# A change to a kernel

A Trainium2 kernel in raw Bass. Each change is traced through the code before it is run; then its result is given, and at the end why.

## The inputs

From the reference program:

~~~python
D_MODEL = 1024
BATCH = 1
SEQ = 256
DEPTH = 1
HEAD_DIM = 64
N_Q_HEADS = D_MODEL // HEAD_DIM
N_KV_HEADS = N_Q_HEADS // 4
Q_PER_KV = N_Q_HEADS // N_KV_HEADS
ATTN_WIDTH = N_Q_HEADS * HEAD_DIM
KV_WIDTH = N_KV_HEADS * HEAD_DIM
WINDOW = 128
ATTN_BLOCK = 128
ROPE_THETA = 10000.0
CONV_WIDTH = D_MODEL
CONV_KERNEL = 3
N_BRANCH = 2
IN_WIDTH = ATTN_WIDTH + 2 * KV_WIDTH + 3 * CONV_WIDTH + N_BRANCH * D_MODEL
N_EXPERTS = 32
TOP_K = 4
D_FF = D_MODEL
SWIGLU_LIMIT = 7.0
SWIGLU_ALPHA = 1.702
MOE_BLOCK = 128
RMS_EPS = 1e-5
kernel_name = "hybrid_swa_shortconv_moe_block"
_drawn_inputs = setup_inputs
def setup_inputs(seed: int = 0) -> dict:
    key = jax.random.key(seed)
    ks = jax.random.split(key, 20)
    f32 = jnp.float32
    nrm = lambda k, shape, s: jax.random.normal(k, shape, f32) * s
    L = DEPTH
    return {
        "x": nrm(ks[0], (BATCH, SEQ, D_MODEL), 1.0),
        "g_mix": 1.0 + nrm(ks[1], (L, D_MODEL), 0.02),
        "w_in": nrm(ks[2], (L, D_MODEL, IN_WIDTH), D_MODEL ** -0.5),
        "b_in": nrm(ks[3], (L, IN_WIDTH), 0.02),
        "sinks": nrm(ks[4], (L, N_Q_HEADS), 0.5),
        "w_conv": nrm(ks[5], (L, CONV_KERNEL, CONV_WIDTH), CONV_KERNEL ** -0.5),
        "w_attn_o": nrm(ks[6], (L, ATTN_WIDTH, D_MODEL), ATTN_WIDTH ** -0.5),
        "w_conv_o": nrm(ks[7], (L, CONV_WIDTH, D_MODEL), CONV_WIDTH ** -0.5),
        "w_out": nrm(ks[8], (L, D_MODEL, D_MODEL), D_MODEL ** -0.5),
        "g_ffn": 1.0 + nrm(ks[9], (L, D_MODEL), 0.02),
        "w_router": nrm(ks[10], (L, D_MODEL, N_EXPERTS), D_MODEL ** -0.5),
        "b_router": nrm(ks[11], (L, N_EXPERTS), 0.01),
        "w_gate": nrm(ks[12], (L, N_EXPERTS, D_MODEL, D_FF), D_MODEL ** -0.5),
        "b_gate": nrm(ks[13], (L, N_EXPERTS, D_FF), 0.02),
        "w_up": nrm(ks[14], (L, N_EXPERTS, D_MODEL, D_FF), D_MODEL ** -0.5),
        "b_up": nrm(ks[15], (L, N_EXPERTS, D_FF), 0.02),
        "w_down": nrm(ks[16], (L, N_EXPERTS, D_FF, D_MODEL), D_FF ** -0.5),
        "b_down": nrm(ks[17], (L, N_EXPERTS, D_MODEL), 0.02),
        "g_final": 1.0 + nrm(ks[18], (D_MODEL,), 0.02),
    }
def setup_inputs(seed=0):
    import zlib
    import numpy as np
    out = dict(_drawn_inputs(seed))
    spreads = {}
    factors = {'sinks': 4.911, 'b_gate': 6.776, 'b_up': 8.0, 'b_down': 6.53, 'g_final': 2.902}
    for name, (base, spread) in spreads.items():
        noise = np.random.default_rng([zlib.crc32(name.encode()), seed]).standard_normal(out[name].shape)
        drawn = base * np.exp(spread * noise) if base else spread * noise
        out[name] = __import__('jax').numpy.asarray(drawn.astype(out[name].dtype))
    for name, factor in factors.items():
        out[name] = (out[name] * factor).astype(out[name].dtype)
    return out
~~~

## The kernel

This version passes the check below. Parts that the changes do not touch are left out, as marked.

~~~python
from contextlib import ExitStack
import concourse.bass as bass
import numpy as np
from concourse import mybir
F32 = mybir.dt.float32
F32R = mybir.dt.float32r
BF16 = mybir.dt.bfloat16
I32 = mybir.dt.int32
U32 = mybir.dt.uint32
ALU = mybir.AluOpType
ACT = mybir.ActivationFunctionType
AX = mybir.AxisListType
P = 128
D = 1024
KB = D // P
T = 256
TT = T // P
HD = 64
NQ = D // HD
NKV = NQ // 4
NE = 32
TOPK = 4
EPS = 1e-5
LIMIT, ALPHA = 7.0, 1.702
CW = 64
CAP = 64
NJ = T * TOPK // CAP - 1
NK = T // CAP - 1
NEVER = 999.0
MASKED = -3.0e38
PW = 256
BQ = D // 4
NIN = 6 * NKV + 2
NP1 = NIN + 12
RING1 = 3
RUN = 4
RUNS = KB // RUN
RING = 36 // RUN
AREAS = RUN // 2
PHYS = [5, 2, 3, 4, 1, 0, 6, 7, 8]
EARLY = 4
EP = 3 * RUNS
UNROLL = 3
MID = NE // UNROLL // 2
HALVED = (EP - 1, RING, NE * EP - 3, NE * EP - 1)
SSQ0 = 2 + 2 * NKV
RSTD0 = 3
WARM, KEEP_WARM = 4, 2
assert EP * UNROLL % RING == 0 and NE % UNROLL == 2
C_ID, C_COL, C_FIRST = 0, 128, 136
C_TRI, C_ONE, C_M0, C_M1 = 136, 264, 392, 520
C_IOTA = 776
C_COS, C_SIN = 840, 1096
C_UP = 1352
C_SEL = 1416
C_W = 1448
def shape_constants():
    c = np.zeros((P, C_W), np.float32)
    p = np.arange(P)
    c[:, C_ID:C_ID + P] = np.eye(P)
    c[:, C_TRI:C_TRI + P] = p[:, None] < p[None, :]
    c[:, C_ONE:C_ONE + P] = 1.0
    c[:, C_M0:C_M0 + P] = np.where(p[None, :] <= p[:, None], 0.0, MASKED)
    dist = p[:, None] + P - np.arange(2 * P)[None, :]
    c[:, C_M1:C_M1 + 2 * P] = np.where((dist >= 0) & (dist < P), 0.0, MASKED)
    c[:, C_IOTA:C_IOTA + CW] = np.where(np.arange(CW) < CAP, np.arange(CW) - NEVER, -5 * T - NEVER)
    half = HD // 2
# ... lines 68 to 77 left out
    def __init__(self, eng, sem):
        self.eng, self.sem, self.n, self.base = eng, sem, 0, 0
    def link(self, ins):
        ins.then_inc(self.sem, 1)
        self.n += 1
        self.eng.wait_ge(self.sem, self.base + self.n)
    def begin_loop(self, i, per_turn):
        self.at, self.per_turn, self.before = self.n, per_turn, self.base
        self.base = self.before + i * per_turn
    def end_loop(self, turns):
        assert self.n - self.at == self.per_turn, (self.n - self.at, self.per_turn)
        self.base = self.before
        self.n = self.at + self.per_turn * turns
def hybrid_block(nc, A, out):
    ctx = ExitStack()
    with ctx:
        def sb(name, shape, dt=F32):
            return ctx.enter_context(nc.sbuf_tensor(name, shape, dt))
        def sem(name):
            return ctx.enter_context(nc.semaphore(name))
# ... lines 98 to 116 left out
        G = sb("G", [P, TT, CW], BF16)
        tri16 = sb("tri16", [P, 2 * P], BF16)
        pos = sb("pos", [P, TT, NE + 1])
        wgt = sb("wgt", [P, TT, NE + 1])
        Mf = sb("Mf", [P, TT, NE])
        Mb = sb("Mb", [P, TT, NE], BF16)
        cnt = sb("cnt", [P, NE])
        novt = sb("novt", [P, 1], I32)
        psum = ctx.enter_context(nc.psum_tensor("psum", [P, 8, 512], F32))
        def slot(s):
            return ring[:, s // AREAS, (s % AREAS) * KB * PW:(s % AREAS + 1) * KB * PW]
        def parts(name, at, shape):
            return nc.alloc_sbuf_tensor_at(name, shape, F32R, offset=at)
        def at_slot(s):
            return ring_at + s * KB * PW * 4
        normed_at, mt_at = at_slot(16), at_slot(17)
        normed = nc.alloc_sbuf_tensor_at("normed", [P, TT, D], F32, offset=normed_at)
        mt = nc.alloc_sbuf_tensor_at("mt", [P, KB, T], F32, offset=mt_at)
        hH, hL = parts("hH", at_slot(4), [P, KB, T]), parts("hL", at_slot(5), [P, KB, T])
        zH, zL = parts("zH", at_slot(6), [P, KB, T]), parts("zL", at_slot(7), [P, KB, T])
        aH, aL = parts("aH", at_slot(8), [P, KB, T]), parts("aL", at_slot(9), [P, KB, T])
        w2 = parts("w2", at_slot(12), [P, 2, 2, 2, KB, P])
        wH, wL = w2[:, :, 0], w2[:, :, 1]
        mH, mL = parts("mH", mt_at, [P, KB, T]), parts("mL", normed_at, [P, KB, T])
        ga = mt
        gc = normed.rearrange("p t (k c) -> p (t k) c", c=T)
        kz = slot(3).rearrange("p (g h t) -> p g h t", g=NKV, h=2)
        h2k = h2b.rearrange("p a t (k i) -> p a (t k) i", k=KB)
        kd = kz.rearrange("p g h t -> p (g h) t")
        kcur = kd[:, 2 * NKV - 1, :]
        ph1 = nc.alloc_sbuf_tensor_at("ph1", [P, 3072], F32, offset=ph1_at)
        kT = ph1[:, 0:512].rearrange("p (b t) -> p b t", b=2)
        V = ph1[:, 512:1024].rearrange("p (a c) -> p a c", a=TT)
        vcur = ph1[:, 1024:1152].rearrange("p (a c) -> p a c", a=TT)
        q = ph1[:, 1152:1664].rearrange("p (b t) -> p b t", b=2)
        sm = work[:, 0:1536]
        pT = work[:, 1536:3072].rearrange("p (n q) -> p n q", q=P)
        raw = work[:, 3072:3584].rearrange("p (b t) -> p b t", b=2)
        swp = work[:, 3584:4096].rearrange("p (b t) -> p b t", b=2)
# ... lines 156 to 161 left out
        S = work[:, 256:512]
# ... lines 163 to 193 left out
        ident, tri, ones = cst[:, C_ID:C_ID + P], cst[:, C_TRI:C_TRI + P], cst[:, C_ONE:C_ONE + P]
        iota = cst[:, C_IOTA:C_IOTA + CW]
        count_up = cst[:, C_UP:C_UP + CW]
        g1T, bT, wcT, g2T = parT[:, 0:8], parT[:, 8:60], parT[:, 60:84], parT[:, 84:92]
        piece_full = [sem(f"piece_full{s}") for s in range(RING1)]
        slot_full = [sem(f"slot_full{s}") for s in range(RING)]
        weights_used = sem("weights_used")
        half_full, half_used = [sem(f"half_full{p}") for p in HALVED], sem("half_used")
        x_in = [sem(f"x_in{t}") for t in range(TT)]
        par_in, cst_in, rest_in, small_in = sem("par_in"), sem("cst_in"), sem("rest_in"), sem("small_in")
        seed_ready = sem("seed_ready")
        picked, pick_ready = sem("picked"), sem("pick_ready")
        bias_in, bias_cut, bias_rest, bias_out = sem("bias_in"), sem("bias_cut"), sem("bias_rest"), sem("bias_out")
        dve_step, act_step, pool_step = sem("dve_step"), sem("act_step"), sem("pool_step")
        ssq_ready, ms_ready, rstd_ready, normed_ready = (sem("ssq_ready"), sem("ms_ready"), sem("rstd_ready"),
                                                         sem("normed_ready"))
        par_turned, par_ready, x_turned, hT_ready = sem("par_turned"), sem("par_ready"), sem("x_turned"), sem("hT_ready")
        blocks_done = sem("blocks_done")
        wH_ready, first_high = sem("wH_ready"), sem("first_high")
        wL0_ready, wL1_ready = sem("wL0_ready"), sem("wL1_ready")
        hH_ready, zH_ready, zL_ready, aH_ready = sem("hH_ready"), sem("zH_ready"), sem("zL_ready"), sem("aH_ready")
        msum_ready, mH_ready = sem("msum_ready"), sem("mH_ready")
        raw_ready, kz_ready, kcur_ready = sem("raw_ready"), sem("kz_ready"), sem("kcur_ready")
        rotated = sem("rotated")
        bank6_read = sem("bank6_read")
        cc_ready, u_ready, vcur_ready = sem("cc_ready"), sem("u_ready"), sem("vcur_ready")
        z_ready, gates_ready = sem("z_ready"), sem("gates_ready")
        scores_ready, max_ready, p_ready, exp_ready = (sem("scores_ready"), sem("max_ready"), sem("p_ready"),
                                                       sem("exp_ready"))
        pT_turned, pT_ready, o_ready = sem("pT_turned"), sem("pT_ready"), sem("o_ready")
        branch_read, merged_ready, x1_ready = sem("branch_read"), sem("merged_ready"), sem("x1_ready")
        x1_turned, xT_ready, logits_ready = sem("x1_turned"), sem("xT_ready"), sem("logits_ready")
        xg_ready, high_ready, rest_ready, mid_ready, low_ready = (sem("xg_ready"), sem("high_ready"), sem("rest_ready"),
                                                                  sem("mid_ready"), sem("low_ready"))
        Gr_ready, slot_r_done, slot_r_ready = sem("Gr_ready"), sem("slot_r_done"), sem("slot_r_ready")
        shifted_ready, topexp_ready, M_ready, ranks_ready = (sem("shifted_ready"), sem("topexp_ready"),
                                                             sem("M_ready"), sem("ranks_ready"))
# ... lines 231 to 241 left out
        def pieces(w):
            return w.rearrange("(k p) n -> p k n", p=P)
# ... lines 244 to 246 left out
        KCOL, VCOL = D // PW, D // PW + 1
        first = (D + 512) // PW
        CB, CC, CX, GA, GC = (first + 4 * n for n in range(5))
        body_cols = [0, CC, CX, CB, GA, GC]
        def phys(r):
            return PHYS[r]
        block = ctx.enter_context(nc.Block())
        @block.sync
        def _(sp):
            def load1(s, src):
                sp.dma_start(slot(s).rearrange("p (k n) -> p k n", k=KB), src).then_inc(piece_full[s], 16)
            for t in range(TT):
                sp.dma_start(xres[:, t, :], A["x"][0, t * P:(t + 1) * P, :]).then_inc(x_in[t], 16)
# ... lines 260 to 267 left out
            def load_run(e, p, r):
                s = phys(p % RING)
                src = experts[r // RUNS][bass.ds(e, 1), :, r % RUNS, :, :]
                sp.dma_start(ring[:, s, :], src.rearrange("a p r n -> p (a r n)")).then_inc(slot_full[s], 16)
            def load_halves(e, p, r, wait):
                s = phys(p % RING)
                src = experts[r // RUNS][e:e + 1, :, r % RUNS, :, :]
                for h, at in enumerate((slice(0, RUN // 2), slice(RUN // 2, RUN))):
                    wait(h)
                    sp.dma_start(ring[:, s, h * RUN * D // 2:(h + 1) * RUN * D // 2],
                                 src[:, :, at, :].rearrange("a p r n -> p (a r n)"),
                                 ).then_inc((half_full[HALVED.index(p)], slot_full[s])[h], 16)
            def slot_split(n):
                sp.wait_ge(wL0_ready, n + (1 - RING1))
                sp.wait_ge(wL1_ready, n + (1 - RING1))
            ahead = [(0, 1), (0, 2), (0, 3), (0, 4), (0, 5), (1, 0)]
            with sp.Fori(0, NKV - 1) as i:
# ... lines 285 to 287 left out
            def place_bias(part):
                if part < 2:
                    sp.wait_ge(bias_cut, part + 1)
                else:
                    sp.wait_ge(bias_rest, 2)
                for quarter in range(4):
                    sp.dma_start(bias3[(2 - part) * NE:(3 - part) * NE, :, quarter * BQ:(quarter + 1) * BQ],
                                 bcut[quarter:P:4, part, :, :]).then_inc(bias_out, 16)
# ... lines 296 to 299 left out
            for nth, src in enumerate(tail):
                if n == NP1 - 2:
                    sp.wait_ge(blocks_done, 2 * (NIN + 2 * NKV - 1))
                    load_run(0, 2, 2)
                if n == NP1 - 1:
                    sp.wait_ge(blocks_done, 2 * (NIN + 2 * NKV))
                    load_run(0, 3, 3)
                if nth == 1:
# ... lines 308 to 319 left out
                if n == NIN + 5:
                    sp.wait_ge(blocks_done, 2 * NIN)
                    load_run(0, 1, 1)
            def load_expert(e, c, wait):
                for r in range(EP):
                    if isinstance(e, int) and e * EP + r in HALVED:
                        load_halves(e, e * EP + r, r, lambda h: wait(r, h))
                    elif wait(r, phys((c * EP + r) % RING)):
                        load_run(e, c * EP + r, r)
            def expert_turn(it, first):
                for c in range(UNROLL):
                    def wait(r, s):
# ... lines 332 to 342 left out
                        else:
                            for area in range(s * AREAS, (s + 1) * AREAS):
                                if area < RING1:
                                    slot_split(max(n for n in range(NP1) if n % RING1 == area) + RING1)
                                elif area == RING1:
                                    sp.wait_ge(blocks_done, 2 * NIN)
                                else:
                                    sp.wait_ge(blocks_done, 2 * (NP1 - 1 if area < 14 else NP1))
                        return True
                    load_expert(it * UNROLL + c, c, wait)
# ... lines 353 to 376 left out
        @block.tensor
        def _(pe):
            def bank(b, lo=0, n=512):
                return psum[:, b, lo:lo + n]
            def project_T(b, n, par, src, between=None):
                high, low = src
                for m in range(2):
                    if m and between is not None:
                        between()
                    pe.wait_ge(wH_ready, n * 2 + (m + 1))
                    for k in range(KB):
                        for x in (low, high):
                            pe.matmul(bank(b, m * T, T), wH[:, par, m, k, :], x[:, k, :], start=(k == 0 and x is low),
                                      stop=False)
                    pe.wait_ge((wL0_ready, wL1_ready)[m], n + 1)
                    for k in range(KB):
                        mm = pe.matmul(bank(b, m * T, T), wL[:, par, m, k, :], high[:, k, :], start=False, stop=(k == KB - 1))
                    mm.then_inc(blocks_done, 1)
            def project(b, n, par, src, between=None, late=None):
                high, low = src
                pe.wait_ge(wH_ready, n * 2 + 2)
                def block(t, ks):
                    for k, x, w in [(k, x, wH) for k in ks for x in (low, high)] + [(k, high, wL) for k in ks]:
                        if True:
                            if w is wL and k == ks[0] and t == 0:
                                pe.wait_ge(wL0_ready, n + 1)
                                pe.wait_ge(wL1_ready, n + 1)
                            mm = pe.matmul(bank(b[t], t * PW, PW).rearrange("p (m n) -> p m n", m=2),
                                           x[:, k, t * P:(t + 1) * P], w[:, par, :, k, :],
                                           start=(k == 0 and x is low), stop=(k == KB - 1 and w is wL))
                    return mm
                if late is not None:
                    for t in range(TT):
                        block(t, range(KB - 2))
                    late()
                for t in range(TT):
                    if t and between is not None:
                        between()
                    mm = block(t, range(KB) if late is None else range(KB - 2, KB))
                mm.then_inc(blocks_done, 2)
            def turn_normed(done):
                for t in range(TT):
                    pe.wait_ge(normed_ready, t + 1)
                    for k in range(KB):
                        tr = pe.transpose(bank(3 + k // 2, (k % 2) * T + t * P, P), normed[:, t, k * P:(k + 1) * P], ident)
                        if t == TT - 1 and k % 2:
                            tr.then_inc(done, 1)
            def project_first(banks, src):
                high, low = src
                for k in range(KB):
# ... lines 427 to 432 left out
                for m in range(2):
                    pe.wait_ge((wL0_ready, wL1_ready)[m], 1)
                    for k in range(KB):
                        mm = pe.matmul(bank(banks[m], 0, T), wL[:, 0, m, k, :], high[:, k, :], start=False, stop=(k == KB - 1))
                    mm.then_inc(blocks_done, 1)
            pe.wait_ge(kz_ready, 1)
            for n in range(WARM):
# ... lines 440 to 450 left out
            with pe.Fori(0, NKV) as i:
                project_T(2, i * 6 + 2, 0, (hH, hL))
                project_T(0, i * 6 + 3, 1, (hH, hL))
                def scores():
                    pe.wait_ge(rotated, i + 2)
                    pe.wait_ge(kcur_ready, i + 1)
                    for m in range(2):
# ... lines 458 to 461 left out
                    for m in range(2):
                        for h in range(2):
                            a = slice(64 * h, 64 * h + 64)
                            mm = pe.matmul(bank(4 + h, m * T, T), q[a, m, P:2 * P], kcur[a, :], start=True,
                                           stop=True, tile_position=(64 * h, 0))
                    mm.then_inc(scores_ready, 1)
                project_T(1, i * 6 + 4, 0, (hH, hL), scores)
                pe.wait_ge(raw_ready, i + 2)
# ... lines 470 to 479 left out
                project_T(1, i * 6 + 7, 1, (hH, hL))
                pe.wait_ge(vcur_ready, i + 1)
                pe.wait_ge(pT_ready, i * 2 + 2)
                pe.wait_ge(bank6_read, i + 1)
                o = psum[:, 6, :].rearrange("p (m t s) -> p m t s", m=2, t=TT)
                for h in range(2):
                    pe.matmul(o[64 * h:64 * h + 64, :, 0, :], vcur[:, 0, :], pT[:, 2 * h:2 * h + 2, :], start=True, stop=True,
                              tile_position=(0, 64 * h))
                for kb in range(2):
                    for h in range(2):
                        mm = pe.matmul(o[64 * h:64 * h + 64, :, 1, :], vcur[:, kb, :],
                                       pT[:, 4 + 4 * h + kb:4 + 4 * h + kb + 3:2, :], start=(kb == 0), stop=(kb == 1),
                                       tile_position=(0, 64 * h))
                mm.then_inc(o_ready, 1)
                pe.wait_ge(z_ready, i + 1)
                pe.wait_ge(gates_ready, i * 2 + 2)
            n = NIN
            for i in range(NKV):
                for src in ((zH, zL), (aH, aL)):
                    if n >= NIN + 3:
                        pe.wait_ge(branch_read, n - NIN - 2)
                    if i == 0 and src[0] is zH:
                        pe.wait_ge(zL_ready, NKV)
                    elif i == 0:
                        pe.wait_ge(bank6_read, NKV + 1)
                    project_T(n % 3, n, n % 2, src)
                    n += 1
            def turn_x1(i):
                pe.wait_ge(x1_ready, i + 1)
                if i == 3:
                    pe.wait_ge(xT_ready, 1)
                for k in range(2):
                    for t in range(TT):
                        at = i * PW + k * P
                        tr = pe.transpose(bank(3 + i % 3, k * T + t * P, P), xres[:, t, at:at + P], ident)
                tr.then_inc(x1_turned, 1)
            def route(i):
                pe.wait_ge(xT_ready, i + 1)
                for k in range(2 * i, 2 * i + 2):
                    for t in range(TT):
                        mm = pe.matmul(bank(7 - t, 0, NE), xT[:, k, t * P:(t + 1) * P], wr[:, k, :],
                                       start=(k == 0), stop=(k == KB - 1))
                if i == NKV - 1:
                    mm.then_inc(logits_ready, 1)
            pe.wait_ge(merged_ready, NKV - 1)
            for i in range(NKV):
                if i == 3:
                    pe.wait_ge(x1_ready, 1)
                project((n % 3, 5 if i == 0 else n % 3), n, n % 2, (mH, mL), None if i == 0 else lambda: turn_x1(i - 1),
                        (lambda: pe.wait_ge(merged_ready, NKV)) if i == 0 else None)
                n += 1
                if i >= 1:
# ... lines 532 to 540 left out
            pe.matmul(bank(7, 128, NE), one16, Mb[:, 0, :], start=True, stop=False)
            pe.matmul(bank(7, 128, NE), one16, Mb[:, 1, :], start=False, stop=True).then_inc(ranks_ready, 1)
            pe.matmul(bank(2), ident, cst[:, 0:512], start=True, stop=True)
            def gather(nth, between=None):
                pe.wait_ge(G_ready, nth + 1)
                for k in range(KB):
                    if k == KB // 2 and between is not None:
                        between()
                    for t in range(TT):
                        for part in range(3):
                            mm = pe.matmul(bank(6, k * CW, CW), h2b[:, part, t, k * P:(k + 1) * P], G[:, t, :],
                                           start=(t == 0 and part == 0), stop=(t == TT - 1 and part == 2))
                mm.then_inc(gathered, 1)
            def spread_r(nth, b=7):
                pe.wait_ge(Gr_ready, nth + 1)
                for t in range(TT):
                    mm = pe.matmul(bank(b, 256, CW), ones, Gr[:, t, :], start=(t == 0), stop=(t == TT - 1))
                mm.then_inc(slot_r_done, 1)
            def wide(b, src, first_p, uses, bias_of, base=None, between=None):
                if bias_of is not None:
                    for h in range(2):
                        pe.matmul(psum[64 * h:64 * h + 64, b, :], chosen[:, :], bias3[:, bias_of, h * 512:(h + 1) * 512],
                                  start=True, stop=False, tile_position=(0, 64 * h))
                for run in range(RUNS):
# ... lines 565 to 576 left out
                    for k2 in range(RUN):
# ... lines 578 to 584 left out
                        if base == 0 and p == 0 and k2 == RUN // 2 - 1:
                            mm.then_inc(half_used, 1)
                    mm.then_inc(weights_used, 1)
            def scatter(nth, chunk, fresh=False):
                pe.wait_ge(ysb_ready, chunk)
                pe.wait_ge(S_ready, chunk)
                for t in range(TT):
                    for h in range(2):
                        pe.matmul(bank(2 * t + h), S[64 * h:64 * h + 64, t * P:(t + 1) * P],
                                  ysb[64 * h:64 * h + 64, :], start=fresh, stop=False, skip_group_check=True,
                                  tile_position=(64 * h, 0)).then_inc(scattered, 1)
            def turn_weights(j):
                pe.wait_ge(Gw_ready, j + 1)
                for t in range(TT):
                    tr = pe.transpose(bank(4, t * P, P), Gw[:, t, :, :].rearrange("p h c -> p (h c)"), ident)
                tr.then_inc(S_turned, 1)
            def turn_act(j):
                pe.wait_ge(act_ready, j + 1)
                for b in range(4):
                    tr = pe.transpose(bank(5, b * P, P), act_runs[:, b // RUN, :, b % RUN], ident)
                tr.then_inc(act_turned, 1)
            def turn_wgt():
                pe.wait_ge(wgt_ready, 1)
                for t in range(TT):
                    tr = pe.transpose(bank(3, t * P, P)[0:NE], wgt[:, t, 0:NE], ident)
                tr.then_inc(wT_turned, 1)
            def spread_down_bias():
                pe.wait_ge(bdn_in, 16)
                pe.wait_ge(x1_ready, NKV)
                for t in range(TT):
                    for h in range(2):
                        pe.matmul(bank(2 * t + h), ident, xres[:, t, h * 512:(h + 1) * 512], start=False, stop=False,
                                  skip_group_check=True)
                        pe.matmul(bank(2 * t + h), wT[:, t * P:(t + 1) * P], bdn[:, h * 512:(h + 1) * 512], start=False,
                                  stop=False, skip_group_check=True).then_inc(scattered, 1)
            def at(j, n):
                return isinstance(j, int) and j == n
# ... lines 622 to 652 left out
            def uses_in(it):
                return lambda p: it * (16 * UNROLL * EP // RING) + 16 * (p // RING + 1)
            def group(it):
                for c in range(UNROLL):
                    expert(it * UNROLL + c, c, uses_in(it))
# ... lines 658 to 694 left out
            with pe.If(nov > 0):
# ... lines 696 to 698 left out
                for t in range(TT):
                    mm = pe.matmul(psum[0:NE, 6, 256:257], Mf[:, t, :], cst[:, C_ONE:C_ONE + 1], start=(t == 0),
                                   stop=(t == TT - 1))
                mm.then_inc(ov_pe, 1)
                pe.wait_ge(ov_dve, 1)
                pe.matmul(psum[0:NE, 6, 300:301], tri[0:NE, 0:NE], ovn, start=True, stop=True).then_inc(ov_pe, 1)
                pe.wait_ge(ov_dve, 2)
                pe.matmul(psum[0:1, 6, 320:320 + NJ], cst[0:NE, C_COL:C_COL + 1], ovE, start=True, stop=True)
                for t in range(TT):
                    pe.matmul(bank(6, 352 + t * NJ, NJ), wT[:, t * P:(t + 1) * P], ovE, start=True, stop=True)
                for t in range(TT):
                    pe.matmul(bank(6, 352 + (2 + t) * NJ, NJ), posT[:, t * P:(t + 1) * P], ovE, start=True, stop=False)
                    mm = pe.matmul(bank(6, 352 + (2 + t) * NJ, NJ), ones[0:NE, :], ovK, start=False, stop=True)
                mm.then_inc(ov_pe, 1)
                with pe.Fori(0, nov) as j:
                    def uses(p):
                        return j * 16 + 16 * ((NE * EP - 1 - p) // RING + 2)
# ... lines 716 to 727 left out
        def _(act_e):
# ... lines 729 to 733 left out
            def square_sums(col):
                for t in range(TT):
                    nc.scalar.activation(normed[:, t, :], xres[:, t, :], ACT.Square,
                                         accum_out=small[:, col + t:col + t + 1]).then_inc(ssq_ready, 1)
            def split_high(n, s, uses, par, fresh=False, rise=1):
                act_e.wait_ge(piece_full[s], uses)
                for m in range(2):
                    if not fresh:
                        act_e.wait_ge(blocks_done, n * 2 + (m - 3))
                    nc.scalar.copy(wH[:, par, m, :, :],
                                   slot(s).rearrange("p (k n) -> p k n", k=KB)[:, :, m * P:(m + 1) * P],
                                   ).then_inc(wH_ready, rise if m == 0 else 1)
            def split_high_in_turn(i, c):
                split_high(i * 6 + (2 + c), (2 + c) % RING1, i * 32 + 16 * ((2 + c) // RING1 + 1), c % 2)
# ... lines 748 to 760 left out
            split_high(2, 2, 16, 0)
            act_e.wait_ge(blocks_done, 2)
            for b in range(2):
                ins = nc.scalar.activation(raw[:, b, :], psum[:, (7, 1)[b], 0:T], ACT.Identity,
# ... lines 765 to 767 left out
            act_e.wait_ge(kz_ready, 1)
            act_e.wait_ge(rotated, 1)
            for odd in range(2):
                for h in range(2):
                    nc.scalar.copy(kd[64 * h:64 * h + 64, odd:NKV:2, :], kT[64 * odd:64 * odd + 64, :, :]).then_inc(kz_ready, 1)
            with act_e.Fori(0, NKV) as i:
                act_e.wait_ge(blocks_done, i * 12 + 6)
                act_e.wait_ge(rotated, i + 1)
                for b in range(2):
                    ins = nc.scalar.activation(raw[:, b, :], psum[:, 2, b * T:(b + 1) * T], ACT.Identity,
                                               bias=bT[:, bass.ds(i * 2 + b, 1)])
                ins.then_inc(raw_ready, 1)
                split_high_in_turn(i, 2)
                act_e.wait_ge(blocks_done, i * 12 + 8)
                for b in range(2):
                    ins = nc.scalar.activation(ccs[:, b, :], psum[:, 0, b * T:(b + 1) * T], ACT.Identity,
# ... lines 784 to 797 left out
                act_e.wait_ge(z_ready, i + 1)
                nc.scalar.copy(zH[:, bass.ds(i * 2, 2), :], ycv).then_inc(zH_ready, 1)
                for which, b, col, due in ((ga, 0, GA, 7), (gc, 1, GC, 8)):
                    act_e.wait_ge(blocks_done, i * 12 + 2 * due)
                    for m in range(2):
                        ins = nc.scalar.activation(which[:, bass.ds(i * 2 + m, 1), :].rearrange("p a t -> p (a t)"),
                                                   psum[:, b, m * T:(m + 1) * T], ACT.Sigmoid,
                                                   bias=bT[:, bass.ds(i * 2 + (2 * col + m), 1)])
                    ins.then_inc(gates_ready, 1)
                    if which is ga:
                        split_high_in_turn(i, 6)
                        act_e.wait_ge(pT_turned, i + 1)
                        nc.scalar.copy(pT[:, 0:4, :].rearrange("p n q -> p (n q)"), psum[:, 3, :]).then_inc(pT_ready, 1)
                        nc.scalar.copy(pT[:, 4:12, :].rearrange("p n q -> p (n q)"),
                                       psum[:, 4:6, :].rearrange("p b n -> p (b n)")).then_inc(pT_ready, 1)
                act_e.wait_ge(o_ready, i + 1)
                nc.scalar.copy(aH[:, bass.ds(i * 2, 2), :].rearrange("p m t -> p (m t)"),
                               psum[:, 6, :]).then_inc(aH_ready, 1)
                act_e.wait_ge(u_ready, i + 1)
                split_high_in_turn(i, 7)
            for n in range(NIN, NIN + 2 * NKV):
                if n in (NIN + 2, NIN + 4):
                    part = (n - NIN - 2) // 2
                    if part == 0:
                        act_e.wait_ge(bias_in, 16 * 2)
                    else:
                        act_e.wait_ge(bias_rest, 1)
                    nc.scalar.copy(bcut[:, part, :, :], bias).then_inc(bias_cut, 1)
                if n > NIN:
                    split_high(n + 1, (n + 1) % RING1, 16 * ((n + 1) // RING1 + 1), (n + 1) % 2)
                i, second = (n - NIN) // 2, (n - NIN) % 2
                if second and i < NKV:
                    act_e.wait_ge(msum_ready, i + 1)
                    nc.scalar.copy(mH[:, 2 * i:2 * i + 2, :], raw).then_inc(mH_ready, 1)
            def cut_high(i):
                act_e.wait_ge(xg_ready, i + 1)
                at = slice(32 * i, 32 * i + 32)
                nc.scalar.copy(h2k[:, 0, :, at], xg[:, i % 2].rearrange("p t k i -> p (t k) i")).then_inc(high_ready, 1)
            def cut_mid(i):
                act_e.wait_ge(rest_ready, i + 1)
                at = slice(32 * i, 32 * i + 32)
                nc.scalar.copy(h2k[:, 1, :, at], xg[:, i % 2].rearrange("p t k i -> p (t k) i")).then_inc(mid_ready, 1)
            def copy_r(nth, b=7):
                act_e.wait_ge(slot_r_done, nth + 1)
                nc.scalar.copy(slot_r, psum[:, b, 256:256 + CW]).then_inc(slot_r_ready, 1)
            def split_piece(n):
                split_high(n, n % RING1, 16 * (n // RING1 + 1), n % 2)
            def turn_piece(i):
                act_e.wait_ge(x1_turned, i + 1)
                nc.scalar.copy(xT[:, 2 * i:2 * i + 2, :].rearrange("p k t -> p (k t)"),
                               psum[:, 3 + i % 3, :]).then_inc(xT_ready, 1)
            n = NIN + 2 * NKV
            split_piece(n + 1)
            act_e.wait_ge(bias_out, 16 * 12)
            for i in range(NKV):
# ... lines 853 to 861 left out
                cut_mid(i)
            act_e.wait_ge(blocks_done, 2 * NP1)
            act_e.dma_start(gbc[:, :], A["g_final"].rearrange("(a d) -> a d", a=1).partition_broadcast(P)).then_inc(gfin_in, 16)
            act_e.wait_ge(shifted_ready, 1)
            nc.scalar.activation(below, below, ACT.Exp).then_inc(topexp_ready, 1)
            def take_act(j, to=aT):
                act_e.wait_ge(act_turned, j + 1)
                nc.scalar.copy(to.rearrange("p (h b) c -> p b h c", h=2),
                               psum[:, 5, :].rearrange("p (b h c) -> p b h c", b=4, h=2)).then_inc(aT_ready, 1)
            def take_y(used):
                act_e.wait_ge(weights_used, used)
                nc.scalar.copy(ysb, psum[:, 7, :]).then_inc(ysb_ready, 1)
            def squash(j):
                act_e.wait_ge(gmin_ready, j + 1)
                nc.scalar.activation(sg, gm, ACT.Sigmoid, scale=ALPHA).then_inc(sig_ready, 1)
# ... lines 877 to 879 left out
            act_e.wait_ge(wT_turned, 1)
            nc.scalar.copy(wT[:, :], psum[0:NE, 3, 0:256]).then_inc(wT_ready, 1)
            for j in range(UNROLL):
                if j == 0:
# ... lines 884 to 923 left out
        def _(dve):
            v = nc.vector
            steps = Steps(dve, dve_step)
            def ms(col):
                v.tensor_scalar(small[:, col + 2:col + 4], small[:, col:col + 2], 1.0 / D, EPS, ALU.mult,
                                ALU.add).then_inc(ms_ready, 1)
            def rotate(dst):
                for quarter in range(4):
                    a, b = 32 * quarter, 32 * (quarter ^ 1)
                    ins = v.tensor_copy(swp[a:a + 32, :, :], raw[b:b + 32, :, :])
                steps.link(ins)
                cos = cst[:, C_COS:C_COS + T].unsqueeze(1).broadcast_to([P, 2, T])
                sin = cst[:, C_SIN:C_SIN + T].unsqueeze(1).broadcast_to([P, 2, T])
                v.tensor_tensor(dst, raw, cos, ALU.mult)
                steps.link(v.tensor_tensor(swp, swp, sin, ALU.mult))
                v.tensor_tensor(dst, dst, swp, ALU.add).then_inc(rotated, 1)
            def split_low(n, par):
                if isinstance(n, int) and n == 0:
                    dve.wait_ge(first_high, 2)
                else:
                    dve.wait_ge(wH_ready, n * 2 + 2)
                s = (n if isinstance(n, int) else par[0]) % RING1
                p2 = n % 2 if isinstance(n, int) else par[1]
                v.tensor_tensor(wL[:, p2, 1, :, :], slot(s).rearrange("p (k n) -> p k n", k=KB)[:, :, P:2 * P],
                                wH[:, p2, 1, :, :].bitcast(F32), ALU.subtract).then_inc(wL1_ready, 1)
            def split_low_in_turn(i, c):
                split_low(i * 6 + (2 + c), (2 + c, c % 2))
# ... lines 951 to 955 left out
            for t in range(TT):
                dve.wait_ge(ssq_ready, t + 1)
                v.tensor_scalar(small[:, 2 + t:3 + t], small[:, t:t + 1], 1.0 / D, EPS, ALU.mult, ALU.add).then_inc(ms_ready, 1)
            for t in range(TT):
                dve.wait_ge(rstd_ready, t + 1)
# ... lines 961 to 977 left out
            rotate(kT)
            dve.wait_ge(blocks_done, 4)
            dve.wait_ge(small_in, 16 * 4)
            v.tensor_tensor(V, psum[:, 6, :].rearrange("p (t c) -> p t c", t=TT), bv.unsqueeze(1).broadcast_to([P, TT, PW]),
                            ALU.add).then_inc(bank6_read, 1)
            for h in range(2):
                ins = v.tensor_copy(sinks.rearrange("p (i h m) -> p i h m", h=2, m=2)[:, :, h, :],
# ... lines 985 to 989 left out
            with dve.Fori(0, NKV) as i:
# ... lines 991 to 1012 left out
                v.tensor_scalar(small[:, 16:24], small[:, 8:16], -1.0, None, ALU.mult).then_inc(max_ready, 1)
                dve.wait_ge(blocks_done, i * 12 + 10)
                dve.wait_ge(cc_ready, i + 1)
                for b in range(2):
# ... lines 1017 to 1033 left out
                v.tensor_tensor(s1, s1, small[:, 44:48].unsqueeze(2).broadcast_to([P, 4, T]), ALU.mult).then_inc(p_ready, 1)
                dve.wait_ge(blocks_done, i * 12 + 12)
                for b in range(2):
                    ins = v.scalar_tensor_tensor(ycv[:, b, :],
# ... lines 1038 to 1047 left out
                dve.wait_ge(zL_ready, i + 1)
                steps.end_loop(NKV)
            dve.wait_ge(gates_ready, 2 * NKV)
            n = NIN
            flat = lambda x: x.rearrange("p m t -> p (m t)")
            for i in range(NKV):
                if i:
                    dve.wait_ge(merged_ready, i)
                if i == 1:
                    dve.wait_ge(bias_cut, 1)
                    v.tensor_tensor(bias, bias, bcut[:, 0, :, :], ALU.subtract).then_inc(bias_rest, 1)
                if i == 2:
                    dve.wait_ge(bias_cut, 2)
                    dve.wait_ge(bias_rest, 1)
                    v.tensor_tensor(bcut[:, 2, :, :], bias, bcut[:, 1, :, :], ALU.subtract).then_inc(bias_rest, 1)
                for gate, tmp in ((gc, raw), (ga, swp)):
                    split_low(n + 1, None)
                    dve.wait_ge(blocks_done, 2 * (n + 1))
                    v.tensor_tensor(flat(tmp), psum[:, n % 3, :], flat(gate[:, 2 * i:2 * i + 2, :]), ALU.mult).then_inc(branch_read, 1)
                    n += 1
                dve.wait_ge(branch_read, 2 * (i + 1))
                v.tensor_tensor(raw, raw, swp, ALU.add).then_inc(msum_ready, 1)
                dve.wait_ge(mH_ready, i + 1)
                v.tensor_tensor(mL[:, 2 * i:2 * i + 2, :], raw, mH[:, 2 * i:2 * i + 2, :].bitcast(F32),
                                ALU.subtract).then_inc(merged_ready, 1)
            dve.wait_ge(merged_ready, NKV)
            sums = small[:, 12:20].rearrange("p (t i) -> p t i", t=TT)
            def scale_x1(i):
                if i >= 2:
                    dve.wait_ge(low_ready, i - 1)
                dve.wait_ge(x1_ready, i + 1)
                for t in range(TT):
                    at = slice(i * PW, (i + 1) * PW)
                    ins = v.tensor_tensor(xg[:, i % 2, t].rearrange("p k i -> p i k"),
                                          xres[:, t, at].rearrange("p (i k) -> p i k", k=KB),
                                          gbc[:, at].rearrange("p (i k) -> p i k", k=KB), ALU.mult)
                ins.then_inc(xg_ready, 1)
            def rest_of(i):
                dve.wait_ge(high_ready, i + 1)
                dve.wait_ge(xg_ready, i + 1)
                flat = xg[:, i % 2].rearrange("p t k i -> p (t k) i")
                v.tensor_tensor(flat, flat, h2k[:, 0, :, 32 * i:32 * i + 32], ALU.subtract).then_inc(rest_ready, 1)
            split_low(n + 1, None)
            dve.wait_ge(gffn_in, 16)
            for i in range(NKV):
                dve.wait_ge(blocks_done, 2 * (n + 1))
                for t in range(TT):
                    xs = xres[:, t, i * PW:(i + 1) * PW]
# ... lines 1096 to 1111 left out
            v.scalar_tensor_tensor(small[:, 8:10], sums[:, :, NKV - 1:NKV].rearrange("p t i -> p (t i)"), 1.0 / D, small[:, 6:8],
                                   ALU.mult, ALU.add).then_inc(ms_ready, 1)
            scale_x1(NKV - 1)
            dve.wait_ge(rstd_ready, 3)
# ... lines 1116 to 1134 left out
            def one_hot(nth, table, at):
                if not (isinstance(nth, int) and nth == 0):
                    dve.wait_ge(gathered, nth)
                for t in range(TT):
                    ins = v.tensor_scalar(G[:, t, :], iota, table[:, t, at], None, ALU.is_equal)
                ins.then_inc(G_ready, 1)
                if not (isinstance(nth, int) and nth == 0):
                    dve.wait_ge(slot_r_done, nth)
                for t in range(TT):
                    ins = v.tensor_scalar(Gr[:, t, :], iota, table[:, t, at], small[:, 10 + t:11 + t], ALU.is_equal, ALU.mult)
                ins.then_inc(Gr_ready, 1)
# ... lines 1146 to 1153 left out
            def one_hot_weights(j, table, weights, at):
                for t in range(TT):
                    ins = v.tensor_scalar(Gw[:, t, :, :], iota.unsqueeze(1).broadcast_to([P, 2, CW]), table[:, t, at],
                                          weights[:, t, at], ALU.is_equal, ALU.mult)
                ins.then_inc(Gw_ready, 1)
            def swiglu(j, used):
                dve.wait_ge(weights_used, used + RUNS)
                v.tensor_scalar(gm, psum[:, 4, :], LIMIT, None, ALU.min).then_inc(gmin_ready, 1)
                dve.wait_ge(gmin_ready, j + 1)
                dve.wait_ge(sig_ready, j + 1)
                steps.link(v.tensor_tensor(gm, gm, sg, ALU.mult))
                dve.wait_ge(weights_used, used + 2 * RUNS)
                steps.link(v.tensor_scalar(uc, psum[:, 5, :], LIMIT, -LIMIT, ALU.min, ALU.max))
                v.scalar_tensor_tensor(act, uc, 1.0, gm, ALU.add, ALU.mult).then_inc(act_ready, 1)
            def take_weights(j):
                dve.wait_ge(S_turned, j + 1)
                v.tensor_copy(S, psum[:, 4, 0:256]).then_inc(S_ready, 1)
            def take_xe(nth, used=None):
                dve.wait_ge(gathered, nth + 1)
                dve.wait_ge(slot_r_ready, nth + 1)
                if used is not None:
                    dve.wait_ge(weights_used, used)
                v.tensor_tensor(xe, psum[:, 6, :].rearrange("p (k c) -> p k c", k=KB),
                                slot_r.unsqueeze(1).broadcast_to([P, KB, CW]), ALU.mult).then_inc(xe_ready, 1)
# ... lines 1178 to 1206 left out
            with dve.If(nov > 0):
# ... lines 1208 to 1211 left out
                steps.link(ins)
                v.tensor_reduce(ovn, ovF, AX.X, ALU.add).then_inc(ov_dve, 1)
                dve.wait_ge(ov_pe, 2)
                v.tensor_copy(ovo, psum[0:NE, 6, 300:301])
# ... lines 1216 to 1238 left out
            def times_gain(b):
                dve.wait_ge(ssq_ready, SSQ0 + b + 1)
                t, at = b // 2, slice((b % 2) * 512, (b % 2 + 1) * 512)
                v.tensor_tensor(normed[:, t, at], psum[:, b, :], gbc[:, at], ALU.mult).then_inc(x2g_ready, 1)
            def mean_square(t):
                dve.wait_ge(ssq_ready, SSQ0 + 2 * t + 2)
                v.tensor_scalar(small[:, 48 + t:49 + t], small[:, 44 + 2 * t:45 + 2 * t], small[:, 45 + 2 * t:46 + 2 * t], EPS,
                                ALU.add, ALU.add).then_inc(ms_ready, 1)
            times_gain(0)
            mean_square(0)
# ... lines 1249 to 1256 left out
        def _(pool):
            g = nc.gpsimd
            def rstd(nth, col):
                pool.wait_ge(ms_ready, nth)
                g.tensor_tensor(small[:, col + 4:col + 6], small[:, col + 2:col + 4],
                                cst[:, C_COL + 1:C_COL + 2].broadcast_to([P, 2]), ALU.pow).then_inc(rstd_ready, 1)
            g.memset(kz, 0.0).then_inc(kz_ready, 1)
            pool.wait_ge(cst_in, 16)
            for t in range(TT):
                pool.wait_ge(ms_ready, t + 1)
                g.tensor_tensor(small[:, 4 + t:5 + t], small[:, 2 + t:3 + t], cst[:, C_COL + 1:C_COL + 2],
                                ALU.pow).then_inc(rstd_ready, 1)
            def split_low(n, s, par):
                if isinstance(n, int) and n == 0:
                    pool.wait_ge(first_high, 1)
                else:
                    pool.wait_ge(wH_ready, n * 2 + 1)
                g.tensor_tensor(wL[:, par, 0, :, :], slot(s).rearrange("p (k n) -> p k n", k=KB)[:, :, 0:P],
                                wH[:, par, 0, :, :].bitcast(F32), ALU.subtract).then_inc(wL0_ready, 1)
# ... lines 1276 to 1292 left out
            def low_of(i):
                pool.wait_ge(mid_ready, i + 1)
                at = slice(32 * i, 32 * i + 32)
                g.tensor_tensor(h2k[:, 2, :, at], xg[:, i % 2].rearrange("p t k i -> p (t k) i"), h2k[:, 1, :, at],
                                ALU.subtract).then_inc(low_ready, 1)
# ... lines 1298 to 1304 left out
            def choose(e, nth):
                if nth is not None:
                    pool.wait_ge(act_turned, nth)
                g.tensor_copy(chosen[:, :], pick[:, bass.ds(e, 1)].broadcast_to([3 * NE, CW])).then_inc(picked, 1)
# ... lines 1309 to 1323 left out
_INS = ["x", "g_mix", "w_in", "b_in", "sinks", "w_conv", "w_attn_o", "w_conv_o", "w_out", "g_ffn", "w_router", "b_router",
        "w_gate", "b_gate", "w_up", "b_up", "w_down", "b_down", "g_final"]
def kernel(**inputs):
# ... lines 1327 to 1332 left out
    for name, a in given.items():
        arrays[f"in_{name}"] = a
        args[name] = nc.dram_tensor(f"in_{name}", a.shape, mybir.dt.from_np(a.dtype), kind="ExternalInput").ap()
    out = nc.dram_tensor("out_0", (1, T, D), F32, kind="ExternalOutput").ap()
# ... lines 1337 to 1340 left out
~~~

## The check

Each version is built for the chip and then run in the instruction-level simulator with its race detector on. The run must end, and the outputs must be finite and agree with the reference within bounds. A version can fail by a data race, a semaphore race, a deadlock, NaN or inf, wrong values, a read of memory that it has not written, or a refusal by the build. The simulator fills memory that was never written with NaN and refuses most reads of bytes that still belong to an earlier tile.

## Change 1, to the kernel above

~~~diff
--- before.py
+++ after.py
@@ -46,6 +46,7 @@
 SSQ0 = 2 + 2 * NKV
 RSTD0 = 3
 WARM, KEEP_WARM = 4, 2
+PAIRS = ((0, 7), (1, 4), (2, 3))
 assert EP * UNROLL % RING == 0 and NE % UNROLL == 2
 C_ID, C_COL, C_FIRST = 0, 128, 136
 C_TRI, C_ONE, C_M0, C_M1 = 136, 264, 392, 520
@@ -133,8 +134,8 @@
         normed = nc.alloc_sbuf_tensor_at("normed", [P, TT, D], F32, offset=normed_at)
         mt = nc.alloc_sbuf_tensor_at("mt", [P, KB, T], F32, offset=mt_at)
         hH, hL = parts("hH", at_slot(4), [P, KB, T]), parts("hL", at_slot(5), [P, KB, T])
-        zH, zL = parts("zH", at_slot(6), [P, KB, T]), parts("zL", at_slot(7), [P, KB, T])
-        aH, aL = parts("aH", at_slot(8), [P, KB, T]), parts("aL", at_slot(9), [P, KB, T])
+        zz, aa = parts("zz", at_slot(6), [P, 2, KB, T]), parts("aa", at_slot(8), [P, 2, KB, T])
+        zH, zL, aH, aL = zz[:, 0], zz[:, 1], aa[:, 0], aa[:, 1]
         w2 = parts("w2", at_slot(12), [P, 2, 2, 2, KB, P])
         wH, wL = w2[:, :, 0], w2[:, :, 1]
         mH, mL = parts("mH", mt_at, [P, KB, T]), parts("mL", normed_at, [P, KB, T])
@@ -209,6 +210,7 @@
                                                          sem("normed_ready"))
         par_turned, par_ready, x_turned, hT_ready = sem("par_turned"), sem("par_ready"), sem("x_turned"), sem("hT_ready")
         blocks_done = sem("blocks_done")
+        low_done, low_taken = sem("low_done"), sem("low_taken")
         wH_ready, first_high = sem("wH_ready"), sem("first_high")
         wL0_ready, wL1_ready = sem("wL0_ready"), sem("wL1_ready")
         hH_ready, zH_ready, zL_ready, aH_ready = sem("hH_ready"), sem("zH_ready"), sem("zL_ready"), sem("aH_ready")
@@ -392,6 +394,21 @@
                     for k in range(KB):
                         mm = pe.matmul(bank(b, m * T, T), wL[:, par, m, k, :], high[:, k, :], start=False, stop=(k == KB - 1))
                     mm.then_inc(blocks_done, 1)
+            def project_both(b, n, par, both, between=None):
+                for m in range(2):
+                    if m and between is not None:
+                        between()
+                    pe.wait_ge(wH_ready, n * 2 + (m + 1))
+                    for k in range(KB):
+                        mm = pe.matmul(bank(b[m]).rearrange("p (x t) -> p x t", x=2), wH[:, par, m, k, :], both[:, :, k, :],
+                                       start=(k == 0), stop=(k == KB - 1))
+                    if m:
+                        mm.then_inc(low_done, 1)
+                    pe.wait_ge((wL0_ready, wL1_ready)[m], n + 1)
+                    for k in range(KB):
+                        mm = pe.matmul(bank(b[m], 0, T), wL[:, par, m, k, :], both[:, 0, k, :], start=False, stop=(k == KB - 1),
+                                       skip_group_check=True)
+                    mm.then_inc(blocks_done, 1)
             def project(b, n, par, src, between=None, late=None):
                 high, low = src
                 pe.wait_ge(wH_ready, n * 2 + 2)
@@ -495,14 +512,14 @@
                 pe.wait_ge(gates_ready, i * 2 + 2)
             n = NIN
             for i in range(NKV):
-                for src in ((zH, zL), (aH, aL)):
+                for src in (zz, aa):
                     if n >= NIN + 3:
                         pe.wait_ge(branch_read, n - NIN - 2)
-                    if i == 0 and src[0] is zH:
+                    if i == 0 and src is zz:
                         pe.wait_ge(zL_ready, NKV)
                     elif i == 0:
                         pe.wait_ge(bank6_read, NKV + 1)
-                    project_T(n % 3, n, n % 2, src)
+                    project_both(PAIRS[n % 3], n, n % 2, src)
                     n += 1
             def turn_x1(i):
                 pe.wait_ge(x1_ready, i + 1)
@@ -815,6 +832,9 @@
                                psum[:, 6, :]).then_inc(aH_ready, 1)
                 act_e.wait_ge(u_ready, i + 1)
                 split_high_in_turn(i, 7)
+            def sum_high(i):
+                act_e.wait_ge(msum_ready, i + 1)
+                nc.scalar.copy(mH[:, 2 * i:2 * i + 2, :], raw).then_inc(mH_ready, 1)
             for n in range(NIN, NIN + 2 * NKV):
                 if n in (NIN + 2, NIN + 4):
                     part = (n - NIN - 2) // 2
@@ -826,9 +846,16 @@
                 if n > NIN:
                     split_high(n + 1, (n + 1) % RING1, 16 * ((n + 1) // RING1 + 1), (n + 1) % 2)
                 i, second = (n - NIN) // 2, (n - NIN) % 2
-                if second and i < NKV:
-                    act_e.wait_ge(msum_ready, i + 1)
-                    nc.scalar.copy(mH[:, 2 * i:2 * i + 2, :], raw).then_inc(mH_ready, 1)
+                if i and not second:
+                    sum_high(i - 1)
+                if not second:
+                    act_e.wait_ge(rotated, NKV + 1)
+                    if i:
+                        act_e.wait_ge(merged_ready, i)
+                act_e.wait_ge(low_done, n - NIN + 1)
+                a, b = PAIRS[n % 3]
+                nc.scalar.copy((raw, swp)[second], psum[:, a:b + 1:b - a, T:2 * T]).then_inc(low_taken, 1)
+            sum_high(NKV - 1)
             def cut_high(i):
                 act_e.wait_ge(xg_ready, i + 1)
                 at = slice(32 * i, 32 * i + 32)
@@ -1063,7 +1090,10 @@
                 for gate, tmp in ((gc, raw), (ga, swp)):
                     split_low(n + 1, None)
                     dve.wait_ge(blocks_done, 2 * (n + 1))
-                    v.tensor_tensor(flat(tmp), psum[:, n % 3, :], flat(gate[:, 2 * i:2 * i + 2, :]), ALU.mult).then_inc(branch_read, 1)
+                    a, b = PAIRS[n % 3]
+                    dve.wait_ge(low_taken, n - NIN + 1)
+                    steps.link(v.tensor_tensor(tmp, psum[:, a:b + 1:b - a, 0:T], tmp, ALU.add))
+                    v.tensor_tensor(flat(tmp), flat(tmp), flat(gate[:, 2 * i:2 * i + 2, :]), ALU.mult).then_inc(branch_read, 1)
                     n += 1
                 dve.wait_ge(branch_read, 2 * (i + 1))
                 v.tensor_tensor(raw, raw, swp, ALU.add).then_inc(msum_ready, 1)
~~~

### Trace

1. The diff, hunk by hunk.
 - `PAIRS` names PSUM bank pairs (0,7), (1,4), (2,3).
 - `zz` and `aa` replace `zH/zL/aH/aL` as parents over slots 6-7 and 8-9; the old names become views.
 - New semaphores `low_done` and `low_taken`.
 - PE: new `project_both` puts half m in bank `b[m]`, product with high in columns 0:256 and with low in 256:512; `low_done` rises once per n and `blocks_done` twice.
 - PE branch loop: calls `project_both(PAIRS[n % 3], ...)` for n = 26..33 (NIN = 26).
 - ACT: `sum_high` is moved one branch later; a new copy goes from PSUM columns T:2T to `raw` or `swp`.
 - DVE: adds PSUM columns 0:T to `tmp`, then multiplies by the gate.

2. Addresses and shapes. One [KB, T] fp32 plane is 8*256*4 = 8192 bytes, and one slot is KB*PW*4 = 8192 bytes. Thus `zz[:, 1]` starts at slot 7 and `aa[:, 1]` at slot 9, exactly as before. The slices `a:b+1:b-a` give 0:8:7 = {0,7}, 1:5:3 = {1,4} and 2:4:1 = {2,3}. Each copy is [P, 2, 256] into `raw` or `swp` of the same shape. The matmul output is 512 fp32, one full bank, with moving operand `both[:, :, k, :]` of 2*256 columns, within the 512 limit. ACT and DVE may both read PSUM, and DVE has only one PSUM input in the add.

3. Arithmetic and accumulation bits. The high pass starts at k = 0 and covers the whole bank. Does the later `start=False` matmul on 0:T add or overwrite? The first matmul set the bits on all 512 columns, and nothing with `start` touches that bank between, so it adds. Columns 0:T hold wH*xH + wL*xH, and T:2T hold wH*xL. Their sum equals the old three terms. `skip_group_check=True` accompanies the continuation after `stop`. This closes.

4. Bank reuse over trips. n = 26 uses (2,3), 27 uses (0,7), 28 uses (1,4), 29 uses (2,3) again. At n = 29 PE waits `branch_read` for 29 - 26 - 2 = 1, which is DVE's multiply for n = 26. That multiply follows `steps.link` on the PSUM add, which follows `low_taken` 1. So both readers of pair (2,3) are done. At n = 33 the wait is 5, which covers n = 30, the previous user of (0,7). Banks 3 and 4 were transposed into for pT; PE waited `pT_ready` at i*2+2 before leaving the attention loop, so ACT's reads of banks 3 to 5 are over. Later, n = 34 goes to banks 1 and 5; PE has waited `merged_ready` 3, covering n up to 31, the last user of bank 1. `turn_x1(0)` writes bank 3 after `late` waited `merged_ready` 4, covering n = 32.

5. `raw` and `swp` ownership. ACT waits `rotated` NKV+1 = 5: one from `rotate(kT)` plus one per attention turn, so the last rotation has finished reading both. For i = 1 ACT waits `merged_ready` 1 before refilling `raw`; the mL subtract that read `raw` raises it. `swp` was read by the earlier `raw + swp` add, whose `msum_ready` `sum_high(0)` waited for. DVE reads `tmp` only after `low_taken` n-25. In the branch turn for `ga`, `swp` is written at the second n. This closes; other aliases in left-out lines are not judged.

6. Can the reordered ACT queue lock up? At n = 26, ACT goes to `low_done` 1; PE needs `wH_ready` 54, produced earlier. At n = 27, ACT runs `split_high(28)`, waiting `blocks_done` 53 and 54, which n = 26 completes to 54. Then `low_done` 2. At n = 28, ACT posts `bias_cut` 1, splits 29, then `sum_high(0)` waits `msum_ready` 1, which DVE reaches from `split_low(28)`, `blocks_done` 56 and `low_taken` 2, all already issued. DVE then posts `merged_ready` 1, on which ACT's `raw` refill waits. DVE at i = 1 waits `bias_cut` 1, already issued before `sum_high(0)`. The last trip, n = 33, needs `low_done` 8 and then `sum_high(3)` gets `msum_ready` 4. No cycle.

7. The moment at which ACT reads. ACT waits `low_done` n-NIN+1, then copies `psum[:, a:b+1:b-a, T:2T]`, from both banks. PE raises it with `if m: mm.then_inc(low_done, 1)`, on the last high matmul of m = 1. For n = 26 the pair is (2,3). Bank 2 is finished: its low-weight matmuls precede the m = 1 high pass in PE program order, and the Trainium skill (TensorE page) says matmuls complete in that order.
 Bank 3 is not finished. After the increment PE runs `pe.wait_ge(wL1_ready, n + 1)` and then eight matmuls to `bank(b[1], 0, T)`, that is bank 3, columns 0:256, all partitions. ACT may be reading bank 3, columns 256:512, at that time.

8. Does a line order those two? PE waits `low_taken` nowhere; only DVE does. `wL1_ready` for n = 26 comes from DVE's `split_low`, which needs `wH_ready` alone and has no tie to ACT's copy of bank 3. In the reverse direction ACT would need `blocks_done` 2*(n+1) before the copy, yet it waits only on `low_done`. Its `split_high(n+1)` wait reaches at most 2n. So nothing orders the pair.

9. Do disjoint columns make it safe? The PSUM page of the Trainium skill says a TensorE write and a ScalarE read in one bank and 32-partition quadrant collide even at disjoint columns, with error and wrong reads; its rule is guarding by bank. Here all four quadrants overlap. The overlap in time is likely: `wL1_ready` is usually prepared ahead, so PE issues the eight matmuls right after the increment, while ACT begins a 512-element copy.

10. The same recurs in banks 7 and 4 for n = 27 and 28, and through n = 33. DVE's read of columns 0:T is safe, waiting both `blocks_done` 2*(n+1) and `low_taken`.

11. Weighing. Addresses, sums, reuse, `raw`/`swp` ownership and queue order all hold. One fault remains: ACT's copy out of `PAIRS[n % 3][1]` against PE's low-weight matmuls into that bank, first at n = 26 in bank 3. It is a PSUM bank conflict with no ordering semaphore. Values would agree if only bytes were compared, which leaves some chance of passing. The forecast is a data race.

Verdict before the run: it fails with a data race (chance of passing: 17 in 100).

### Result

The version failed with a data race.

~~~text
PsumBankConflict: PSUM bank conflict (core 0): Activation READ(psum) and the earlier PE WRITE(psum) both use PSUM bank 3, partitions 0-31, and nothing orders them: the earlier instruction is PE instruction #1407 and engine Activation is only synchronized with PE instructions through #1399.
Prior Instruction I-1057 :  PE Matmult out=[dt.float32@psum_set+1536:[[4096, 128], [1, 256]]] in=[dt.float32r@zz_53_set+1792:[[4096, 128], [1, 256]], dt.float32r@w2_55_set+3968:[[8192, 128], [1, 128]]] start_tensor_calc=False stop_tensor_calc=True tile_size=(128, 128) tile_position=(0, 0)  update:S[blocks_done]++1
Current Instruction I-3934 : ACT TensorCopy wait:S[low_done]>=1 out=[dt.float32@work_set+3072:[[5120, 128], [1, 512]]] in=[dt.float32@psum_set+1280:[[4096, 128], [512, 2], [1, 256]]]  update:S[low_taken]++1
~~~

## Trying a fix

Steps 7 and 8 found this fault. The message's ACT copy, released by `low_done` >= 1, reads from `psum_set+1280`, columns 256:512 of banks 2 and 3. PE's matmul at `psum_set+1536` is the low-weight pass into bank 3, columns 0:256, which only `blocks_done` covers.

~~~diff
--- before.py
+++ after.py
@@ -211,5 +211,5 @@
         par_turned, par_ready, x_turned, hT_ready = sem("par_turned"), sem("par_ready"), sem("x_turned"), sem("hT_ready")
         blocks_done = sem("blocks_done")
-        low_done, low_taken = sem("low_done"), sem("low_taken")
+        low_taken = sem("low_taken")
         wH_ready, first_high = sem("wH_ready"), sem("first_high")
         wL0_ready, wL1_ready = sem("wL0_ready"), sem("wL1_ready")
@@ -403,6 +403,4 @@
                         mm = pe.matmul(bank(b[m]).rearrange("p (x t) -> p x t", x=2), wH[:, par, m, k, :], both[:, :, k, :],
                                        start=(k == 0), stop=(k == KB - 1))
-                    if m:
-                        mm.then_inc(low_done, 1)
                     pe.wait_ge((wL0_ready, wL1_ready)[m], n + 1)
                     for k in range(KB):
@@ -853,5 +851,5 @@
                     if i:
                         act_e.wait_ge(merged_ready, i)
-                act_e.wait_ge(low_done, n - NIN + 1)
+                act_e.wait_ge(blocks_done, 2 * (n + 1))
                 a, b = PAIRS[n % 3]
                 nc.scalar.copy((raw, swp)[second], psum[:, a:b + 1:b - a, T:2 * T]).then_inc(low_taken, 1)
~~~

`blocks_done` at 2 * (n + 1) includes the last low-weight matmul of either bank, and `low_taken` still holds DVE back. The risk is a cycle: PE now also needs DVE's `split_low(n)` before ACT copies, but that runs in turn n - 1, before DVE waits for copy n. `split_high(n + 1)` already precedes the wait. Left-out users of banks 3, 4 and 7 could hide a second conflict, a small risk. Chance of passing: 87 in 100.

The patched version passed the check.

The run confirms that waiting for `blocks_done` at 2 * (n + 1) closes the conflict, in the check and not on a chip. It cures the fault but gives up the copy's overlap with the last low-weight pass; bank `b[0]` was already complete at 2 * n + 1. Alternatively, PE could wait for `low_taken` before the m = 1 low pass. The forecast's "turn n - 1" is shown from n = 27 on; for n = 26 that split precedes the branch loop.

## Why change 1 failed

The deciding rule is that two engines must not touch one bank and quadrant together, even at disjoint columns; it comes from the Trainium skill's PSUM page. Before the change the printed ACT code read no PSUM in the branch loop, and DVE read the branch banks after `blocks_done` reached 2 * (n + 1). A chip would be harmed wherever the accesses overlap: the page reports the collision error and wrong data in the reads.

The trace in hindsight. The forecast of the trace was right. Steps 7 and 8 decided it, and step 9 supplied the bank rule.

The counts hold on recomputation: `split_high(28)` waits for 53 and 54, the `branch_read` wait at n = 33 is 5 and covers n = 30, and `split_high(n + 1)` waits for at most 2n. The claim in step 9 that `wL1_ready` is "usually prepared ahead" is a guess about timing; the missing order does not need it.

The failing run confirms the conflict in bank 3 at n = 26. The recurrences of step 10 in banks 7 and 4 follow from the code, but no run showed them. The patched version passed with the same bank pairs, so the bank reuse of step 4 and the queue order of step 6 held in the check.

To carry over. When an increment is moved to the middle of a PSUM accumulation so that another engine can read finished columns early, list the matmuls after it that still write the same bank and 32-partition quadrant. Disjoint columns give no protection, so the reader must wait for the last write to each bank and quadrant it reads, or the later writes must wait for the reader.
